# A change to a kernel

A Trainium2 kernel in raw Bass. Each change is traced through the code before it is run; then its result is given, and at the end why.

## The inputs

From the reference program:

~~~python
D_MODEL = 1024
BATCH = 1
SEQ = 1024
DEPTH = 1
DEC_BATCH = 8
DEC_SEQ = 1
PAST_LEN = 8192
PAGE_SIZE = 128
CONV_DIM = D_MODEL // 2
CONV_GROUPS = 8
CONV_WIDTH = 3
N_HEADS = 8
V_HEAD_DIM = (D_MODEL - CONV_DIM) // N_HEADS
QK_NOPE_DIM = 64
QK_ROPE_DIM = 32
Q_RANK = 384
KV_RANK = 256
MIX_DIM = CONV_DIM + N_HEADS * V_HEAD_DIM
IN_DIM = 3 * CONV_DIM + Q_RANK + KV_RANK + QK_ROPE_DIM
D_FF = -(-8 * D_MODEL // 768) * 256
ROPE_THETA = 10000.0
Q_BLOCK = 128
LN_EPS = 1e-5
RMS_EPS = 1e-6
ALPHA = (2 * DEPTH) ** 0.25
BETA = (8 * DEPTH) ** -0.25
SM_SCALE = (QK_NOPE_DIM + QK_ROPE_DIM) ** -0.5
NEG_INF = -1e30
kernel_name = 'hymba_conv_mla_deepnorm_adaln_step'
_drawn_inputs = setup_inputs
def setup_inputs(seed: int = 0) -> dict:
    key = jax.random.key(seed)
    ks = jax.random.split(key, 26)
    f32 = jnp.float32
    n_pages = PAST_LEN // PAGE_SIZE
    n_phys = (5 * DEC_BATCH * n_pages) // 4
    def nrm(k, shape, s):
        return jax.random.normal(k, shape, f32) * s
    page_table = jax.random.permutation(ks[5], n_phys)[:DEC_BATCH * n_pages].reshape(DEC_BATCH, n_pages).astype(jnp.int32)
    return {
        'x_prompt': nrm(ks[0], (BATCH, SEQ, D_MODEL), 1.0),
        'x_sample': nrm(ks[1], (DEC_BATCH, DEC_SEQ, D_MODEL), 1.0),
        'cache_latent': nrm(ks[2], (DEPTH, n_phys, PAGE_SIZE, KV_RANK), 1.0),
        'cache_k_rope': nrm(ks[3], (DEPTH, n_phys, PAGE_SIZE, QK_ROPE_DIM), 1.0),
        'state_conv': nrm(ks[4], (DEPTH, DEC_BATCH, CONV_WIDTH - 1, CONV_DIM), 1.0),
        'page_table': page_table,
        'c_prompt': nrm(ks[6], (BATCH, D_MODEL), 1.0),
        'c_sample': nrm(ks[7], (DEC_BATCH, D_MODEL), 1.0),
        'w_ada': nrm(ks[8], (DEPTH, D_MODEL, 6 * D_MODEL), 0.1 * D_MODEL ** -0.5),
        'b_ada': nrm(ks[9], (DEPTH, 6 * D_MODEL), 0.01),
        'w_in': nrm(ks[10], (DEPTH, D_MODEL, IN_DIM), D_MODEL ** -0.5),
        'conv_w': nrm(ks[11], (DEPTH, CONV_WIDTH, CONV_DIM), CONV_WIDTH ** -0.5),
        'g_q': 1.0 + nrm(ks[12], (DEPTH, Q_RANK), 0.02),
        'g_kv': 1.0 + nrm(ks[13], (DEPTH, KV_RANK), 0.02),
        'w_uq': nrm(ks[14], (DEPTH, Q_RANK, N_HEADS, QK_NOPE_DIM + QK_ROPE_DIM), Q_RANK ** -0.5),
        'w_uk': nrm(ks[15], (DEPTH, KV_RANK, N_HEADS, QK_NOPE_DIM), KV_RANK ** -0.5),
        'w_uv': nrm(ks[16], (DEPTH, KV_RANK, N_HEADS, V_HEAD_DIM), KV_RANK ** -0.5),
        'w_o': nrm(ks[17], (DEPTH, MIX_DIM, D_MODEL), BETA * MIX_DIM ** -0.5),
        'ln1_g': 1.0 + nrm(ks[18], (DEPTH, D_MODEL), 0.02),
        'ln1_b': nrm(ks[19], (DEPTH, D_MODEL), 0.01),
        'w_gate': nrm(ks[20], (DEPTH, D_MODEL, D_FF), D_MODEL ** -0.5),
        'w_up': nrm(ks[21], (DEPTH, D_MODEL, D_FF), D_MODEL ** -0.5),
        'w_down': nrm(ks[22], (DEPTH, D_FF, D_MODEL), BETA * D_FF ** -0.5),
        'ln2_g': 1.0 + nrm(ks[23], (DEPTH, D_MODEL), 0.02),
        'ln2_b': nrm(ks[24], (DEPTH, D_MODEL), 0.01),
    }
def setup_inputs(seed=0):
    import zlib
    import numpy as np
    out = dict(_drawn_inputs(seed))
    spreads = {}
    factors = {'cache_latent': 8.0,
     'cache_k_rope': 8.0,
     'g_q': 8.0,
     'g_kv': 2.703,
     'ln1_g': 2.79,
     'ln1_b': 5.432,
     'ln2_g': 2.904,
     'ln2_b': 5.696}
    for name, (base, spread) in spreads.items():
        noise = np.random.default_rng([zlib.crc32(name.encode()), seed]).standard_normal(out[name].shape)
        drawn = base * np.exp(spread * noise) if base else spread * noise
        out[name] = __import__('jax').numpy.asarray(drawn.astype(out[name].dtype))
    for name, factor in factors.items():
        out[name] = (out[name] * factor).astype(out[name].dtype)
    return out
~~~

## The kernel

This version passes the check below. Parts that the changes do not touch are left out, as marked.

~~~python
from contextlib import ExitStack
import concourse.bass as bass
from concourse import mybir
F32 = mybir.dt.float32
F32R = mybir.dt.float32r
I32 = mybir.dt.int32
U32 = mybir.dt.uint32
ALU = mybir.AluOpType
ACT = mybir.ActivationFunctionType
AX_X = mybir.AxisListType.X
P = 128
D = 1024
KD = D // P
SEQ = 1024
NS = 8
TT = SEQ + NS
CONV = 512
# ... lines 18 to 20 left out
QR, KVR = 384, 256
# ... lines 22 to 30 left out
CH = [(0, 384), (384, 384), (768, TT - 768)]
NEG = -1e30
class Order:
    def __init__(self, eng, sem, base=0):
        self.eng, self.sem, self.base, self.n = eng, sem, base, 0
# ... lines 36 to 39 left out
    def wait(self):
        self.eng.wait_ge(self.sem, self.base + self.n)
    def then(self, ins):
        self.mark(ins).wait()
def wait(eng, sem, value):
    if not isinstance(value, int) or value > 0:
        eng.wait_ge(sem, value)
class Core:
    def __init__(self, nc, ctx):
        self.nc, self.ctx = nc, ctx
        self.stage_sems = []
        self.ps = ctx.enter_context(nc.psum_tensor("ps", [P, 8, 512], F32))
        self.ident = self.sb("ident", [P, P])
        self.modT = self.sb("modT", [P, 6 * KD, NS + 1])
        self.attn_sT = self.sb("attn_sT", [P, KC, NS])
    def sb(self, name, shape, dt=F32):
        return self.ctx.enter_context(self.nc.sbuf_tensor(name, shape, dt))
# ... lines 57 to 59 left out
    def lasting_sem(self, name):
        return self.ctx.enter_context(self.nc.semaphore(name))
# ... lines 62 to 81 left out
def phase_sample(core, io, S):
    nc = core.nc
    with ExitStack() as scope:
        def sb(name, shape, dt=F32):
            return scope.enter_context(nc.sbuf_tensor(name, shape, dt))
        sem = core.sem
        ps, ident, modT = core.ps, core.ident, core.modT
        ring = sb("ring", [P, RING, TOK * KVR])
# ... lines 90 to 185 left out
        with nc.Block() as block:
# ... lines 187 to 221 left out
            def _(pool):
# ... lines 223 to 230 left out
                def join(s):
                    pool.wait_ge(e_out, s + 1)
                    pool.wait_ge(o_out, GPS * (s + 1))
                    acc = o_row[:, s % 2, 0:KVR + 1]
# ... lines 235 to 324 left out
            def _(pe):
# ... lines 326 to 415 left out
                def score(g):
# ... lines 417 to 421 left out
                    for half in range(2):
                        for a in TILES_AT:
                            rows = slice(32 * a, 32 * a + 32)
# ... lines 425 to 428 left out
                    for a in TILES_AT:
                        rows = slice(32 * a, 32 * a + 32)
# ... lines 431 to 623 left out
class DecodeJoin:
    def __init__(self, core, scope, S):
        self.core, self.lat_s, self.s_new, self.last_stored = core, S["lat_s"], S["s_new"], S["last_stored"]
        self.rows_in, self.top_out, self.e_out, self.normed, self.turned, self.oT_out, self.valued, self.done = (
            core.lasting_sem("join_" + n) for n in ("rows_in", "top", "e", "normed", "turned", "oT", "valued", "done"))
        self.order = core.lasting_sem("join_order")
        self.fetches = NS + 2 * H
    def make_room(self, over, w_uv):
        self.w_uv = w_uv
        self.rows, self.lat_rows, self.s_rows, self.m_all, self.m_top, self.e_all, self.fin, self.den, self.oT = over(
            ("o_rows", [NS * H, PARTS, OW], F32), ("lat_rows", [NS * H, KVR], F32), ("s_rows", [NS * H, 1], F32),
            ("m_all", [NS * H, PARTS + 1], F32), ("m_top", [NS * H, 1], F32), ("e_all", [NS * H, PARTS + 1], F32),
            ("o_fin", [NS * H, KVR + 1], F32), ("den", [NS * H, 1], F32), ("oT_s", [P, KV, NS, H], F32))
# ... lines 637 to 644 left out
        order = Order(dve, self.order)
# ... lines 646 to 661 left out
    def turn(self, pe, bank):
        pe.wait_ge(self.normed, 1)
        for k in range(KV):
            last = pe.transpose(self.core.ps[:, bank, k * 64:(k + 1) * 64], self.fin[:, k * P:(k + 1) * P],
                                self.core.ident[0:64, 0:64])
        last.then_inc(self.turned, 1)
# ... lines 668 to 684 left out
def phase_input(core, io, M):
# ... lines 686 to 690 left out
    with ExitStack() as scope:
        def sb(name, shape, dt=F32):
            return scope.enter_context(nc.sbuf_tensor(name, shape, dt))
# ... lines 694 to 721 left out
        projected, sq1, squared, mean, root, normed = (sem(n) for n in (
# ... lines 723 to 741 left out
        NC = 3 * KC
        cols = [(n // 3) * P + CONV * (0, 2, 1)[n % 3] for n in range(NC)]
# ... lines 744 to 762 left out
        with nc.Block() as block:
# ... lines 764 to 810 left out
            def _(pe):
# ... lines 812 to 819 left out
                def turn(t):
                    pe.wait_ge(normed, t + 1)
                    wait(pe, t_lo, t)
                    if t == 0:
                        pe.wait_ge(order_s, 2)
                        pe.wait_ge(us_order, 1)
                    for k in range(KQ):
                        pe.transpose(ps[:, TB, k * P:(k + 1) * P], cn[:, t % 2, k * P:(k + 1) * P], ident[:])
                    for k in range(KV):
                        pe.transpose(ps[:, TB + 1, k * P:(k + 1) * P], cn[:, t % 2, QR + k * P:QR + (k + 1) * P], ident[:])
                    pe.transpose(ps[0:ROPE, TB + 1, 256:384], cn[:, t % 2, QR + KVR:], ident[:]).then_inc(turned, 1)
# ... lines 831 to 844 left out
                def convolve(u):
                    n, c = u // 3, u % 3
                    t0, tn = CH[c]
# ... lines 848 to 885 left out
            def _(act):
# ... lines 887 to 910 left out
                for t in range(NT):
# ... lines 912 to 919 left out
                    act.activation(stat[:, t % 2, 4:6], stat[:, t % 2, 2:4], ACT.Sqrt).then_inc(root, 1)
# ... lines 921 to 930 left out
                for n in range(NC):
# ... lines 932 to 939 left out
                    if n % 3 == 0:
                        for c, (t0, tn) in enumerate(CH):
# ... lines 942 to 944 left out
                            act.activation(hy[:, t0:t0 + tn], ps[:, u % 6, 0:tn], ACT.Copy).then_inc(read, 1)
                    if n % 3 == 2:
                        for c, (t0, tn) in enumerate(CH):
                            v = 3 * (n // 3) + c
                            act.wait_ge(gated, v + 1)
                            act.activation(Mc[:, 0, n // 3, t0:t0 + tn], o32[:, v % 2, 0:tn], ACT.Copy).then_inc(o_hi, 1)
            @block.gpsimd
            def _(pool):
                for n in range(2 * NT):
# ... lines 954 to 956 left out
                    pool.tensor_tensor(at[:, 1], u32[:].rearrange("p (k n) -> p k n", n=P), at[:, 0].bitcast(F32), ALU.subtract).then_inc(u_lo, 1)
# ... lines 958 to 960 left out
            def _(dve):
                order = Order(dve, order_s)
                usorder = Order(dve, us_order)
                def modulate(t, h):
# ... lines 965 to 972 left out
                    dve.tensor_tensor(at, at, shift, ALU.add).then_inc(x_32, 1)
                def low_w(k):
                    dve.wait_ge(wn_hi, k + 1)
                    dve.tensor_tensor(w_nat[1][:, k], wn_raw(k), w_nat[0][:, k].bitcast(F32), ALU.subtract).then_inc(wn_lo, 1)
                def lo(t):
# ... lines 978 to 984 left out
                    dve.tensor_tensor(krT[ROPE * 2:ROPE * 3, 1, tok], ps[0:ROPE, TB + 1, 256:384],
                                      krT[ROPE * 2:ROPE * 3, 0, tok].bitcast(F32), ALU.subtract).then_inc(t_lo, 1)
                def split_lo(j):
# ... lines 988 to 990 left out
                    dve.tensor_tensor(at[:, 1], raw[:, f], at[:, 0].bitcast(F32), ALU.subtract).then_inc(wc_lo, 1)
# ... lines 992 to 1008 left out
                for t in range(NT):
# ... lines 1010 to 1015 left out
                    dve.tensor_scalar(st[:, 3:4], st[:, 1:2], 1.0 / KVR, RMS_EPS, ALU.mult, ALU.add).then_inc(mean, 1)
# ... lines 1017 to 1028 left out
                    dve.wait_ge(root, t + 1)
                    order.then(dve.reciprocal(st[:, 4:6], st[:, 4:6]))
                    order.mark(dve.scalar_tensor_tensor(c[:, 0:QR], ps[:, b, 0:QR], st[:, 4:5], gq[:], ALU.mult, ALU.mult))
                    dve.scalar_tensor_tensor(c[:, QR:QR + KVR], ps[:, b + 1, 0:KVR], st[:, 5:6], gkv[:],
                                             ALU.mult, ALU.mult).then_inc(normed, 1)
# ... lines 1034 to 1049 left out
                for n in range(NC):
# ... lines 1051 to 1070 left out
                    if n % 3 == 2:
                        for c, (t0, tn) in enumerate(CH):
# ... lines 1073 to 1079 left out
                            dve.tensor_tensor(Mc[:, 1, k, t0:t0 + tn], o32[:, v % 2, 0:tn],
                                              Mc[:, 0, k, t0:t0 + tn].bitcast(F32), ALU.subtract).then_inc(o_lo, 1)
                dve.wait_ge(o_lo, 3 * KC)
class FirstHeads:
    def __init__(self, core, ahead):
        w = ahead["qkv_w"]
        self.raw, self.v_raw, self.mask = ahead["qk_raw"], ahead["v_raw"], ahead["mask"]
        self.uk = w[:, 0:2 * KV * P].rearrange("p (a k n) -> p a k n", a=2, n=P)
        self.uq = [w[:, (2 * KV + 2 * KQ * j) * P:(2 * KV + 2 * KQ * (j + 1)) * P].rearrange("p (a k n) -> p a k n", a=2, n=P) for j in range(2)]
        self.uv = w[:, 2 * D:4 * D].rearrange("p (a k n) -> p a k n", a=2, n=H * VD)
        self.uk_raw = self.raw[:, 0:KV * P].rearrange("p (k n) -> p k n", n=P)
        self.uq_raw = [self.raw[:, (KV + KQ * j) * P:(KV + KQ * (j + 1)) * P].rearrange("p (k n) -> p k n", n=P) for j in range(2)]
        self.qk_in, self.hi, self.lo, self.trig_in, self.mask_ok = (
            core.sem("first_" + n) for n in ("qk_in", "hi", "lo", "trig_in", "mask"))
        self.v_in = [core.sem("first_v_in0"), core.sem("first_v_in1")]
        self.parts = [(self.uk, self.uk_raw), (self.uq[0], self.uq_raw[0]), (self.uq[1], self.uq_raw[1])]
    def load(self, sp, io):
        uq_d = io["w_uq"][0].rearrange("(k p) h d -> p k h d", p=P)
        sp.dma_start(self.uk_raw, io["w_uk"][0].rearrange("(k p) h d -> p k (h d)", p=P)[:, :, 0:P]).then_inc(self.qk_in, 16)
        for j in range(2):
            for dst, src in ROTARY_COLUMNS:
                sp.dma_start(self.uq_raw[j][:, :, dst], uq_d[:, :, j, src]).then_inc(self.qk_in, 16)
# ... lines 1102 to 1114 left out
    def split_lo(self, dve, j):
        dve.wait_ge(self.hi, j + 1)
        if j < 3:
            w, raw = self.parts[j]
            dve.tensor_tensor(w[:, 1], raw, w[:, 0].bitcast(F32), ALU.subtract).then_inc(self.lo, 1)
        else:
            dve.tensor_tensor(self.uv[:, 1, j - 3], self.v_raw[:], self.uv[:, 0, j - 3].bitcast(F32), ALU.subtract).then_inc(self.lo, 1)
# ... lines 1122 to 1127 left out
def phase_prompt_attention(core, io, M):
# ... lines 1129 to 1134 left out
    with ExitStack() as scope:
        def sb(name, shape, dt=F32):
            return scope.enter_context(nc.sbuf_tensor(name, shape, dt))
# ... lines 1138 to 1156 left out
        first = M["first"]
# ... lines 1158 to 1194 left out
        BY_ACT = [(k0 == 0) if len(OF_UNIT[u]) == 2 else u % 2 == 0 for u, k0, n in BATCHES]
# ... lines 1196 to 1204 left out
        def copied(eng, b):
            done = sum(on_act == BY_ACT[b] for on_act in BY_ACT[:b + 1])
            eng.wait_ge(pt_act if BY_ACT[b] else pt_dve, done)
# ... lines 1208 to 1213 left out
        with nc.Block() as block:
            @block.sync
            def _(sp):
                uq_d = io["w_uq"][0].rearrange("(k p) h d -> p k h d", p=P)
                uk_d = io["w_uk"][0].rearrange("(k p) h d -> p k (h d)", p=P)
                def load_q(j):
                    for dst, src in ROTARY_COLUMNS:
                        sp.dma_start(uq_raw[:, :, dst], uq_d[:, :, j, src]).then_inc(uq_in[j % 2], 16)
# ... lines 1222 to 1235 left out
            def _(pool):
                def rotary(item):
# ... lines 1238 to 1240 left out
                    pool.tensor_tensor(r1[NOPE:HD], r1[NOPE:HD], r2[NOPE:HD], ALU.add).then_inc(r_sum, 1)
                    pool.wait_ge(r_hi, count(item))
                    pool.tensor_tensor(at[:, 1], r1[NOPE:HD], at[:, 0].bitcast(F32), ALU.subtract).then_inc(r_lo, 1)
                def out_lo(k):
# ... lines 1245 to 1248 left out
                    pool.tensor_tensor(at[:, 1], o32[:], at[:, 0].bitcast(F32), ALU.subtract).then_inc(a_lo, 1)
# ... lines 1250 to 1356 left out
            def _(pe):
# ... lines 1358 to 1366 left out
                def project(item):
# ... lines 1368 to 1370 left out
                    if kind == "q":
                        pe.wait_ge(*((uq_lo, i - 1) if i > 1 else (first.lo, 3)))
                        left = [[uq_of(i)[:, hl, k] for hl in range(2)] for k in range(KQ)]
                        right = [[cqT[:, hl, k, c * 512:(c + 1) * 512] for hl in range(2)] for k in range(KQ)]
                    if kind == "k":
                        pe.wait_ge(*((uk_lo, i) if i else (first.lo, 3)))
                        left = [[uk_of(i)[:, hl, k] for hl in range(2)] for k in range(KV)]
                        right = [[latT[:, hl, k, c * 512:(c + 1) * 512] for hl in range(2)] for k in range(KV)]
                    if kind == "v":
                        pe.wait_ge(first.lo, 5)
# ... lines 1381 to 1410 left out
                def turn(u):
                    pe.wait_ge(exp_out, u + 1)
                    for b in OF_UNIT[u]:
                        k0, n = BATCHES[b][1:]
                        if b >= 2:
                            copied(pe, b - 2)
                        emptied(TURN + b % 2)
                        for j in range(n):
                            last = pe.transpose(ps[:, TURN + b % 2, j * P:(j + 1) * P],
                                                prob[:, u % 2, (k0 + j) * P:(k0 + j + 1) * P], ident[:])
                        last.then_inc(turned, 1)
# ... lines 1422 to 1444 left out
                pe.wait_ge(M["join"].done, 2)
# ... lines 1446 to 1463 left out
            def _(dve):
                order = Order(dve, sample_set)
                def split_q(j):
                    dve.wait_ge(uq_hi, j - 1)
                    dve.tensor_tensor(uq2[:, j % 2, 1], uq_raw, uq2[:, j % 2, 0].bitcast(F32), ALU.subtract).then_inc(uq_lo, 1)
                def split_k(i):
                    dve.wait_ge(uk_hi, i)
                    dve.tensor_tensor(uk2[:, 1], uk, uk2[:, 0].bitcast(F32), ALU.subtract).then_inc(uk_lo, 1)
# ... lines 1472 to 1492 left out
                def inverse(k):
                    dve.wait_ge(exp_out, 4 * k + 4)
                    dve.reciprocal(sums[:, 4 * k:4 * k + 4], sums[:, 4 * k:4 * k + 4]).then_inc(inv_out, 1)
# ... lines 1496 to 1509 left out
                dve.wait_ge(first.mask_ok, 2)
                dve.tensor_copy(mask_r[:], first.mask[:]).then_inc(const_set, 1)
                dve.wait_ge(first.trig_in, 16)
# ... lines 1513 to 1516 left out
                for n in range(STEPS):
# ... lines 1518 to 1534 left out
                    if n == 12:
                        dve.wait_ge(const_late, 2)
                        order.then(dve.tensor_copy(Ma[:, 0, :, SEQ:], core.attn_sT[:]))
                        order.then(dve.tensor_tensor(Ma[:, 1, :, SEQ:], core.attn_sT[:], Ma[:, 0, :, SEQ:].bitcast(F32), ALU.subtract))
                dve.wait_ge(a_lo, NU // 4)
# ... lines 1540 to 1549 stand in the diff
        self.b = sb(name + "_b", [P, D])
        self.st = sb(name + "_st", [P, nb, 2, 6])
        self.mv = sb(name + "_mv", [P, nb, 5])
        self.g_d, self.b_d = g, b
        s = lambda n: core.sem(f"{name}_{n}")
        self.gb_in, self.x_in, self.turned = s("gb_in"), [s(f"x_in{j}") for j in range(nb)], s("turned")
        self.summed, self.var, self.root_out, self.normed = s("summed"), s("var"), s("root"), s("normed")
        self.scaled, self.done, self.order = s("scaled"), s("done"), s("order")
        self.recip, self.factored, self.scaled_dve = s("recip"), s("factored"), s("scaled_dve")
        self.done_dve = s("done_dve")
    def load_gb(self, eng):
# ... lines 1561 to 1571 stand in the diff
            last = pe.transpose(self.core.ps[0:rows, self.banks[t % nk] + m // 4, (m % 4) * P:(m % 4 + 1) * P],
# ... lines 1573 to 1579 stand in the diff
        dve.wait_ge(self.x_in[s], 16 * (t // self.nb + 1))
        if freed:
            freed(dve, t)
        dve.scalar_tensor_tensor(y, self.x[0:rows, s], ALPHA,
                                 self.core.ps[0:rows, b:b + 2, :].rearrange("p b n -> p (b n)"),
                                 ALU.mult, ALU.add).then_inc(self.summed, 1)
        dve.wait_ge(self.summed, t + 1)
        for h in range(2):
            last = dve.bn_stats(st[:, h], y[:, h * 512:(h + 1) * 512])
        last.then_inc(self.order, 1)
        dve.wait_ge(self.order, 2 * t + 1)
        dve.bn_aggr(mv[:, 0:2], st.rearrange("p a b -> p (a b)")).then_inc(self.order, 1)
# ... lines 1592 to 1613 stand in the diff
        freed(dve, t)
        dve.scalar_tensor_tensor(self.y[0:rows, s], self.x[0:rows, s], ALPHA,
# ... lines 1616 to 1622 stand in the diff
            last = dve.bn_stats(st[:, h], y[:, h * 512:(h + 1) * 512])
        last.then_inc(self.order, 1)
        dve.wait_ge(self.order, 2 * t + 1)
# ... lines 1626 to 1646 stand in the diff
    def __init__(self, core):
        sb = core.nc.sbuf_tensor
        with ExitStack() as here:
            self.cq = here.enter_context(sb("wo_in_cq", [P, 2 * KQ, 2, 512], F32R))
            self.lat = here.enter_context(sb("wo_in_lat", [P, 4, 512], F32R))
            self.raw = here.enter_context(sb("wo_head_raw", [P, 2, KD * P], F32))
        self.w_in = [core.lasting_sem("head_in0"), core.lasting_sem("head_in1")]
        self.hi, self.lo = core.lasting_sem("head_hi"), core.lasting_sem("head_lo")
# ... lines 1655 to 1670 left out
    def split_lo(self, dve, m):
        dve.wait_ge(self.hi, m + 1)
        dve.tensor_tensor(self.at(m, 1), self.raw_of(m), self.at(m, 0).bitcast(F32), ALU.subtract).then_inc(self.lo, 1)
    def products(self, pe, X, ps, m, ks):
        t0, tn = CH[0]
        for k in ks:
            for i, (a, x) in enumerate(split_passes([self.w(m, hl, k) for hl in range(2)], [X(hl, k)[:, t0:t0 + tn] for hl in range(2)])):
                last = pe.matmul(ps[:, self.BANKS[m], 0:tn], a, x, start=k == 0 and i == 0, stop=k == KD - 1 and i == 2)
        return last
def phase_output_ffn(core, io, M):
    nc = core.nc
    ps, ident, modT = core.ps, core.ident, core.modT
    sem = core.sem
    X, Xh, head = M["X"], M["Xh"], M["head"]
# ... lines 1685 to 1690 stand in the diff
        with ExitStack() as s:
            wo = f32(s, "wo_hl", [P, KD, 2, KD, P], F32R)
            yT = f32(s, "yT", [P, 2, KD, 384])
            tiles = dict(ln1_y=f32(s, "ln1_y", [P, 3, D]))
            us = f32(s, "u2_s", [P, KD, NS])
            tiles["ln1_st"] = f32(s, "ln1_st", [P, 3, 2, 6])
            tiles["ln1_mv"] = f32(s, "ln1_mv", [P, 3, 5])
# ... lines 1698 to 1702 left out
            tiles["ln1_x"] = f32(s, "ln1_x", [P, 3, D])
            tiles["ln1_g"], tiles["ln1_b"] = f32(s, "ln1_g", [P, D]), f32(s, "ln1_b", [P, D])
        w = f32(outer, "wf_hl", [P, 2, 2, 2, KD, P], F32R)
        wd = f32(outer, "wd_hl", [P, 2, 2, D], F32R)
        hid = f32(outer, "hid", [P, 2, 2, TT], F32R)
        gate, h32 = f32(outer, "gate", [P, 2, 384]), f32(outer, "h32", [P, 2, 384])
        acc = f32(outer, "acc", [P, KD, TT])
        with ExitStack() as s:
# ... lines 1711 to 1720 stand in the diff
        x1_stored = [sem(f"x1_stored{j}") for j in range(3)]
        cs_turned, cs_out, cs_stored, us_order = sem("cs_turned"), sem("cs_out"), sem("cs_stored"), sem("us2_order")
        wo_d = io["w_o"][0].rearrange("(k p) (m n) -> m p k n", p=P, n=P)
# ... lines 1724 to 1749 left out
        def freed(dve, t):
            if t >= 3:
                dve.wait_ge(stored[t % 3], 16 * (t // 3))
        with nc.Block() as block:
            @block.sync
            def _(sp):
                def body(i):
                    for s in range(2):
                        n = i * 2 + s
                        gu_done, d_done = (x if isinstance(i, int) else sp.to_reg(x) for x in (n * 2 - 2, n - 1))
                        cols = bass.ds(n * P, P)
                        for j, d in enumerate((wg_d, wu_d)):
# ... lines 1762 to 1764 left out
                            sp.dma_start(raw[:, s, j], d[:, :, cols]).then_inc(gu_in[s], 16)
# ... lines 1766 to 1782 left out
                for t in range(9):
                    rows = TILES[t][1]
                    norm1.wait_done(sp, t)
                    sp.dma_start(io["x1_scratch"][t * P:t * P + rows, :], norm1.y[0:rows, t % 3]).then_inc(x1_stored[t % 3], 16)
                    if t + 3 < 9:
                        norm1.load_x(sp, t + 3)
                    if t == 6:
                        sp.wait_ge(norm1.summed, 9)
# ... lines 1791 to 1798 left out
                sp.wait_ge(d_lo, NF)
                norm.load_x(sp, 0)
                norm.load_gb(sp)
# ... lines 1802 to 1811 stand in the diff
                for j in range(3):
                    sp.wait_ge(stored[j], 48)
# ... lines 1814 to 1822 stand in the diff
                    rows = TILES[t][1]
                    if what == "z":
                        if t % 3 == 0:
# ... lines 1826 to 1830 left out
                        t0 = t * P - CH[t // 3][0]
                        norm1.turn(pe, t, lambda m: y_at(t // 3)[:, m, t0:t0 + rows])
                    else:
                        norm1.wait_done(pe, t)
                        if t < 6:
                            wait(pe, u_lo, 2 * t)
                        elif t < 8:
                            pe.wait_ge(norm1.summed, t + 2)
# ... lines 1839 to 1846 left out
                def gate_up(g, bank, s, c):
                    t0, tn = CH[c]
# ... lines 1849 to 1855 left out
                def down_sum(c, q):
                    t0, tn = CH[c]
                    m, j = q % KD, 0
                    for s in range(2):
                        for a, x in split_passes([wd[:, s, hl, m * P:(m + 1) * P] for hl in range(2)],
                                                 [hid[:, s, hl, t0:t0 + tn] for hl in range(2)]):
# ... lines 1862 to 1864 left out
                def body(i):
# ... lines 1866 to 1873 left out
                    for c in range(3):
                        pe.wait_ge(h_lo, i * 6 + 4 + c)
                        for q in range(8 * c, 8 * c + 8):
# ... lines 1877 to 1888 stand in the diff
                pe.wait_ge(gated, 1)
                for k in range(KC):
                    last = pe.transpose(ps[0:2 + NS, 7, k * P:(k + 1) * P], kept[:, k], ident[:])
                last.then_inc(cs_turned, 1)
                for c, (t0, tn) in enumerate(CH):
                    for m in range(HEAD if c == 0 else 0, KD):
# ... lines 1895 to 1899 left out
                        for k in range(KD):
                            for a, x in split_passes([head.w(m, hl, k) if m < HEAD else wo[:, m, hl, k] for hl in range(2)],
                                                     [X(hl, k)[:, t0:t0 + tn] for hl in range(2)]):
# ... lines 1903 to 1934 left out
                for c in range(3):
# ... lines 1936 to 1948 left out
                    if c:
                        turn_z(3 * c - 1)
                        pe.wait_ge(norm.summed, 3 * c)
# ... lines 1952 to 1960 left out
            def _(act):
# ... lines 1962 to 1979 left out
                def hidden(at, b, s, c, before, reused=None):
                    t0, tn = CH[c]
# ... lines 1982 to 1988 left out
                    act.activation(hid[:, s, 0, t0:t0 + tn], h32[:, b, 0:tn], ACT.Copy).then_inc(h_hi, 1)
                def body(i):
                    for s in range(2):
# ... lines 1992 to 1997 left out
                            split_gu(0, i + 2)
                        act.wait_ge(d_in[s], i * 16 + 16)
                        act.wait_ge(down, i * 24)
# ... lines 2001 to 2010 stand in the diff
                def normal(t):
                    norm.root(act, t)
                    norm.scale(act, t)
                late = []
                for c, (t0, tn) in enumerate(CH):
                    for m in range(KD):
# ... lines 2017 to 2021 left out
                        if c == 2:
                            if m == 0:
                                act.wait_ge(norm1.turned, 3)
# ... lines 2025 to 2056 left out
                for c in range(3):
                    if c:
                        gate_z(c - 1)
# ... lines 2060 to 2065 left out
                            split_d(s)
                    else:
                        norm.root(act, 3 * c - 3)
                    hidden(at + 1, 1, 1, c, True, (LAST - 1) * 24 + 8 * (c + 1))
# ... lines 2070 to 2079 stand in the diff
                def event(what, t):
                    if what == "z":
                        norm1.stats(dve, t, freed1)
                        norm1.factors(dve, t)
                    elif t < 8:
                        for h in range(2):
                            dve.wait_ge(back, 2 * t + h + 1)
                            order_u.then(dve.tensor_tensor(four(t, h), four(t, h), factor(4, h), ALU.mult))
                            dve.tensor_tensor(four(t, h), four(t, h), factor(3, h), ALU.add).then_inc(u_32, 1)
                        for h in range(2):
                            dve.wait_ge(u_hi, 2 * t + h + 1)
                            dve.tensor_tensor(Xh[h][:, 1, :, t * P:(t + 1) * P], four(t, h),
                                              Xh[h][:, 0, :, t * P:(t + 1) * P].bitcast(F32), ALU.subtract).then_inc(u_lo, 1)
                    else:
                        for h in range(2):
# ... lines 2095 to 2100 left out
                            dve.tensor_tensor(Xh[h][:, 1, :, SEQ:], part, Xh[h][:, 0, :, SEQ:].bitcast(F32),
                                              ALU.subtract).then_inc(u_lo, 1)
                def split_lo(s, n):
                    for j in range(2):
                        dve.wait_ge(gu_hi, n * 2 + j + 1)
                        dve.tensor_tensor(w[:, s, j, 1], raw[:, s, j], w[:, s, j, 0].bitcast(F32), ALU.subtract).then_inc(gu_lo, 1)
                def split_d(s, n):
                    dve.wait_ge(d_hi, n + 1)
                    dve.tensor_tensor(wd[:, s, 1], raw_d[:, s], wd[:, s, 0].bitcast(F32), ALU.subtract).then_inc(d_lo, 1)
                def hidden(at, b, s, c, before):
                    t0, tn = CH[c]
# ... lines 2112 to 2117 left out
                    dve.tensor_tensor(hid[:, s, 1, t0:t0 + tn], h32[:, b, 0:tn],
                                      hid[:, s, 0, t0:t0 + tn].bitcast(F32), ALU.subtract).then_inc(h_lo, 1)
                def add(base, q):
                    t0, tn = CH[q // KD]
# ... lines 2122 to 2125 left out
                    dve.tensor_tensor(at, ps[:, 4 + q % 4, 0:tn], at, ALU.add).then_inc(added, 1)
# ... lines 2127 to 2137 left out
                for m in range(HEAD, KD):
                    dve.wait_ge(w_hi, m - HEAD + 1)
                    dve.tensor_tensor(wo[:, m, 1], wo_raw[:, m % 2], wo[:, m, 0].bitcast(F32), ALU.subtract).then_inc(w_lo, 1)
# ... lines 2141 to 2169 left out
                for q in range(24):
                    t0, tn = CH[q // KD]
                    dve.wait_ge(down, q + 1)
                    dve.tensor_copy(acc[:, q % KD, t0:t0 + tn], ps[:, 4 + q % 4, 0:tn]).then_inc(added, 1)
# ... lines 2174 to 2176 left out
                for c in range(3):
# ... lines 2178 to 2183 left out
                    else:
                        norm.sum(dve, t, freed)
                        norm.sum(dve, t + 1, freed)
                        norm.moments(dve, t)
                    hidden(at + 1, 1, 1, c, True)
                    if c:
                        norm.factors(dve, t)
                        norm.sum(dve, t + 2, freed)
                    for m in range(KD):
                        add(LAST * 24, 8 * c + m)
                        if c and m in (1, 4):
                            norm.moments(dve, t + (1 if m == 1 else 2))
                        if c and m in (2, 5):
# ... lines 2197 to 2209 stand in the diff
        io["o_scratch"] = nc.dram_tensor("o_scratch", [NS, PARTS, H, OW], F32, kind="Internal").ap()
        new_token = dict(lat_s=core.sb("lat_s", [NS, KVR]), s_new=core.sb("s_new", [NS, H]),
                         last_stored=core.lasting_sem("last_stored"))
        ahead = dict(x_in=[core.lasting_sem(f"ahead_x{t}") for t in range(2)], wn_in=[core.lasting_sem(f"ahead_w{t}") for t in range(2)])
        with ExitStack() as below:
            for name, cols in (("mix", 2 * 2 * KC * TT), ("kept", KC * (2 + NS)), ("cq_lat", 2 * (KQ + KV) * SEQ),
                               ("u", 2 * KD * TT), ("state_conv_T", KC * NS * 2 + KC * 3)):
                below.enter_context(nc.sbuf_tensor(name + "_below", [P, cols], F32))
            ahead["x_nat"] = below.enter_context(nc.sbuf_tensor("x_nat", [P, 2, D], F32))
            ahead["wn_raw"] = below.enter_context(nc.sbuf_tensor("wn_raw", [P, 2, NAT], F32))
        decode_scope = ExitStack()
        with decode_scope:
            def sb(name, shape, dt=F32):
                return decode_scope.enter_context(nc.sbuf_tensor(name, shape, dt))
            S = dict(new_token, ahead=ahead, kr_s=sb("kr_s", [NS, ROPE]),
# ... lines 2225 to 2230 left out
def prompt(core, io, new_token, ahead):
    nc = core.nc
    io["x1_scratch"] = nc.dram_tensor("x1_scratch", [TT, D], F32, kind="Internal").ap()
    with ExitStack() as behind:
# ... lines 2235 to 2237 left out
        ahead["qkv_w"] = behind.enter_context(nc.sbuf_tensor("qkv_w", [P, 4 * D], F32R))
        ahead["qk_raw"] = behind.enter_context(nc.sbuf_tensor("qk_raw", [P, D], F32))
        ahead["mask"] = behind.enter_context(nc.sbuf_tensor("mask", [P, P], F32))
# ... lines 2241 to 2243 left out
        ahead["v_raw"] = behind.enter_context(nc.sbuf_tensor("v_raw", [P, H * VD], F32))
    Mc, Ma = core.sb("mix_conv", [P, 2, KC, TT], F32R), core.sb("mix_attn", [P, 2, KC, TT], F32R)
    c_flat, a_flat = (m[:].rearrange("p a k t -> p (a k t)") for m in (Mc, Ma))
    M = dict(ahead=ahead, wn_in_Mc=wn_in_Mc, wn_in_Ma=wn_in_Ma, Mc=Mc, Ma=Ma, Xh=(Mc, Ma), X=lambda hl, k: (Mc, Ma)[k // KC][:, hl, k % KC, :],
# ... lines 2248 to 2250 left out
    with ExitStack() as scope:
        def sb(name, shape, dt=F32):
            return scope.enter_context(nc.sbuf_tensor(name, shape, dt))
        M["head"] = OutputHead(core)
        M["cqT"], M["latT"] = sb("cqT_hl", [P, 2, KQ, SEQ], F32R), sb("latT_hl", [P, 2, KV, SEQ], F32R)
        with ExitStack() as inner:
            M["U"] = inner.enter_context(nc.sbuf_tensor("U", [P, 2, KD, TT], F32R))
            M["stateT"] = inner.enter_context(nc.sbuf_tensor("stateT", [P, KC, NS, 2], F32))
            M["convT"] = inner.enter_context(nc.sbuf_tensor("convT", [P, KC, 3], F32))
# ... lines 2260 to 2286 left out
    arrays, io = {}, {}
    for name, a in given.items():
        arrays[f"in_{name}"] = a
        io[name] = nc.dram_tensor(f"in_{name}", a.shape, mybir.dt.from_np(a.dtype), kind="ExternalInput").ap()
    for name, shape in _OUTS:
        io[name] = nc.dram_tensor(f"out_{name}", shape, F32, kind="ExternalOutput").ap()
# ... lines 2293 to 2295 left out
~~~

## The check

Each version is built for the chip and then run in the instruction-level simulator with its race detector on. The run must end, and the outputs must be finite and agree with the reference within bounds. A version can fail by a data race, a semaphore race, a deadlock, NaN or inf, wrong values, a read of memory that it has not written, or a refusal by the build. The simulator fills memory that was never written with NaN and refuses most reads of bytes that still belong to an earlier tile.

## Change 1, to the kernel above

~~~diff
--- before.py
+++ after.py
@@ -1540,10 +1540,10 @@
 TILES = [(t, P) for t in range(SEQ // P)] + [(SEQ // P, NS)]
 CHT = [[0, 1, 2], [3, 4, 5], [6, 7, 8]]
 class Norm:
-    def __init__(self, core, sb, name, x_rows, g, b, banks, buffers, pool_cols):
+    def __init__(self, core, sb, name, x_rows, g, b, banks, buffers, tiles):
         self.core, self.banks, self.x_rows = core, banks, x_rows
         self.nb = nb = buffers
-        self.pool_cols = pool_cols
+        self.tiles = tiles
         self.x = sb(name + "_x", [P, nb, D])
         self.y = sb(name + "_y", [P, nb, D])
         self.g = sb(name + "_g", [P, D])
@@ -1561,11 +1561,11 @@
         eng.dma_start(self.g[:], self.g_d.partition_broadcast(P)).then_inc(self.gb_in, 16)
         eng.dma_start(self.b[:], self.b_d.partition_broadcast(P)).then_inc(self.gb_in, 16)
     def load_x(self, eng, t):
-        rows = TILES[t][1]
+        rows = self.tiles[t][1]
         wait(eng, self.summed, t - self.nb + 1)
         eng.dma_start(self.x[0:rows, t % self.nb], self.x_rows(t)).then_inc(self.x_in[t % self.nb], 16)
     def turn(self, pe, t, zT):
-        rows = TILES[t][1]
+        rows = self.tiles[t][1]
         nk = len(self.banks)
         wait(pe, self.summed, t - nk + 1)
         for m in range(KD):
@@ -1573,7 +1573,7 @@
                                 zT(m), self.core.ident[:])
         last.then_inc(self.turned, 1)
     def stats(self, dve, t, freed=None):
-        rows, s = TILES[t][1], t % self.nb
+        rows, s = self.tiles[t][1], t % self.nb
         b = self.banks[t % len(self.banks)]
         y, st, mv = self.y[0:rows, s], self.st[0:rows, s], self.mv[0:rows, s]
         dve.wait_ge(self.turned, t + 1)
@@ -1592,22 +1592,22 @@
         dve.wait_ge(self.order, 2 * t + 2)
         dve.tensor_scalar(mv[:, 2:3], mv[:, 1:2], LN_EPS, None, ALU.add).then_inc(self.var, 1)
     def root(self, act, t):
-        rows, mv = TILES[t][1], self.mv[0:TILES[t][1], t % self.nb]
+        rows, mv = self.tiles[t][1], self.mv[0:self.tiles[t][1], t % self.nb]
         act.wait_ge(self.var, t + 1)
         act.activation(mv[:, 3:4], mv[:, 2:3], ACT.Sqrt).then_inc(self.root_out, 1)
     def factors(self, dve, t):
-        mv = self.mv[0:TILES[t][1], t % self.nb]
+        mv = self.mv[0:self.tiles[t][1], t % self.nb]
         dve.wait_ge(self.root_out, t + 1)
         dve.reciprocal(mv[:, 3:4], mv[:, 3:4]).then_inc(self.recip, 1)
         dve.wait_ge(self.recip, t + 1)
         dve.tensor_scalar(mv[:, 4:5], mv[:, 0:1], mv[:, 3:4], -1.0, ALU.mult, ALU.mult).then_inc(self.factored, 1)
     def scale(self, act, t):
-        rows, s = TILES[t][1], t % self.nb
+        rows, s = self.tiles[t][1], t % self.nb
         y, mv = self.y[0:rows, s], self.mv[0:rows, s]
         act.wait_ge(self.factored, t + 1)
         act.activation(y, y, ACT.Identity, bias=mv[:, 4:5], scale=mv[:, 3:4]).then_inc(self.normed, 1)
     def sum(self, dve, t, freed):
-        rows, s = TILES[t][1], t % self.nb
+        rows, s = self.tiles[t][1], t % self.nb
         b = self.banks[t % len(self.banks)]
         dve.wait_ge(self.turned, t + 1)
         dve.wait_ge(self.x_in[s], 16 * (t // self.nb + 1))
@@ -1616,7 +1616,7 @@
                                  self.core.ps[0:rows, b:b + 2, :].rearrange("p b n -> p (b n)"),
                                  ALU.mult, ALU.add).then_inc(self.summed, 1)
     def moments(self, dve, t):
-        rows, s = TILES[t][1], t % self.nb
+        rows, s = self.tiles[t][1], t % self.nb
         y, st, mv = self.y[0:rows, s], self.st[0:rows, s], self.mv[0:rows, s]
         dve.wait_ge(self.summed, t + 1)
         for h in range(2):
@@ -1626,21 +1626,27 @@
         dve.bn_aggr(mv[:, 0:2], st.rearrange("p a b -> p (a b)")).then_inc(self.order, 1)
         dve.wait_ge(self.order, 2 * t + 2)
         dve.tensor_scalar(mv[:, 2:3], mv[:, 1:2], LN_EPS, None, ALU.add).then_inc(self.var, 1)
-    def affine(self, eng, t, on_pool, cols=None, first=0):
-        rows, s = TILES[t][1], t % self.nb
-        cols = slice(0, cols or self.pool_cols) if on_pool else slice(self.pool_cols, D)
-        scaled, done = (self.scaled, self.done) if on_pool else (self.scaled_dve, self.done_dve)
-        y = self.y[0:rows, s, cols]
-        if t == first:
-            eng.wait_ge(self.gb_in, 32)
-        eng.wait_ge(self.normed, t + 1)
-        eng.tensor_tensor(y, y, self.g[0:rows, cols], ALU.mult).then_inc(scaled, 1)
-        eng.wait_ge(scaled, t - first + 1)
-        eng.tensor_tensor(y, y, self.b[0:rows, cols], ALU.add).then_inc(done, 1)
+    def affine(self, pool, t):
+        rows, s = self.tiles[t][1], t % self.nb
+        y = self.y[0:rows, s]
+        if t == 0:
+            pool.wait_ge(self.gb_in, 32)
+        pool.wait_ge(self.normed, t + 1)
+        pool.tensor_tensor(y, y, self.g[0:rows], ALU.mult).then_inc(self.scaled, 1)
+        pool.wait_ge(self.scaled, t + 1)
+        pool.tensor_tensor(y, y, self.b[0:rows], ALU.add).then_inc(self.done, 1)
+    def affine_from_moments(self, dve, t, k):
+        rows, s = self.tiles[t][1], t % self.nb
+        y, mv = self.y[0:rows, s], self.mv[0:rows, s]
+        dve.wait_ge(self.gb_in, 32)
+        dve.scalar_tensor_tensor(y, y, mv[:, 0:1], self.g[0:rows], ALU.subtract, ALU.mult).then_inc(self.scaled_dve, 1)
+        dve.wait_ge(self.root_out, t + 1)
+        dve.reciprocal(mv[:, 3:4], mv[:, 3:4]).then_inc(self.recip, 1)
+        dve.wait_ge(self.recip, t + 1)
+        dve.wait_ge(self.scaled_dve, k)
+        dve.scalar_tensor_tensor(y, y, mv[:, 3:4], self.b[0:rows], ALU.mult, ALU.add).then_inc(self.done_dve, 1)
     def wait_done(self, eng, t):
         eng.wait_ge(self.done, t + 1)
-        if self.pool_cols < D:
-            eng.wait_ge(self.done_dve, t + 1)
 class OutputHead:
     PARTS_OF_W = 4
     BANKS = (7, 0, 1, 2)
@@ -1685,6 +1691,8 @@
     HEAD = head.PARTS_OF_W
     NF = FF // P
     LAST = NF // 2 - 1
+    TILES2 = TILES[0:6] + [TILES[8], TILES[6], TILES[7]]
+    ON_POOL = 7
     with ExitStack() as outer:
         def f32(scope, name, shape, dt=F32):
             return scope.enter_context(nc.sbuf_tensor(name, shape, dt))
@@ -1711,10 +1719,10 @@
             raw, raw_d = f32(s, "wf_raw", [P, 2, 2, KD, P]), f32(s, "wd_raw", [P, 2, D])
         def x_rows(t):
             return io["x_prompt"][0, t * P:(t + 1) * P, :] if t < 8 else io["x_sample"].rearrange("b s d -> (b s) d")
-        norm1 = Norm(core, lambda name, shape: tiles[name], "ln1", x_rows, io["ln1_g"][0], io["ln1_b"][0], (4, 6), 3, D)
+        norm1 = Norm(core, lambda name, shape: tiles[name], "ln1", x_rows, io["ln1_g"][0], io["ln1_b"][0], (4, 6), 3, TILES)
         norm = Norm(core, lambda name, shape: f32(outer, name, shape), "ln2",
-                    lambda t: io["x1_scratch"][t * P:t * P + TILES[t][1], :],
-                    io["ln2_g"][0], io["ln2_b"][0], (4, 6), 3, 768)
+                    lambda t: io["x1_scratch"][TILES2[t][0] * P:TILES2[t][0] * P + TILES2[t][1], :],
+                    io["ln2_g"][0], io["ln2_b"][0], (4, 6), 3, TILES2)
         w_in_s = [sem("wo_in0"), sem("wo_in1")]
         w_hi, w_lo, summed, gated, gated_s = (sem("wo_" + n) for n in ("hi", "lo", "summed", "gated", "gated_s"))
         back, u_order, u_32, u_hi, u_lo = (sem("u2_" + n) for n in ("back", "order", "32", "hi", "lo"))
@@ -1802,10 +1810,12 @@
                 norm.load_x(sp, 1)
                 norm.load_x(sp, 2)
                 for t in range(9):
-                    rows = TILES[t][1]
-                    dst = io["y_prompt"][0, t * P:(t + 1) * P, :] if t < 8 else io["y_sample"].rearrange("b s d -> (b s) d")
-                    sp.wait_ge(norm.done, t + 1)
-                    wait(sp, norm.done_dve, t - 5)
+                    t0, rows = TILES2[t][0] * P, TILES2[t][1]
+                    dst = io["y_prompt"][0, t0:t0 + rows, :] if t0 < SEQ else io["y_sample"].rearrange("b s d -> (b s) d")
+                    if t < ON_POOL:
+                        sp.wait_ge(norm.done, t + 1)
+                    else:
+                        sp.wait_ge(norm.done_dve, t - ON_POOL + 1)
                     sp.dma_start(dst, norm.y[0:rows, t % 3]).then_inc(stored[t % 3], 16)
                     if t + 3 < 9:
                         norm.load_x(sp, t + 3)
@@ -1814,9 +1824,9 @@
             @block.gpsimd
             def _(pool):
                 for t in range(9):
-                    norm1.affine(pool, t, True)
-                for t in range(9):
-                    norm.affine(pool, t, True, cols=D if t < 6 else 768)
+                    norm1.affine(pool, t)
+                for t in range(ON_POOL):
+                    norm.affine(pool, t)
             @block.tensor
             def _(pe):
                 def event(what, t):
@@ -1877,12 +1887,12 @@
                             pe.wait_ge(added, i * 24 + q - 3)
                             down_sum(c, q)
                 def turn_z(t):
-                    rows = TILES[t][1]
-                    if t == 8:
+                    t0, rows = TILES2[t][0] * P, TILES2[t][1]
+                    if t0 == SEQ:
                         pe.wait_ge(zs_gated, 1)
                     else:
                         pe.wait_ge(z_gated, 8 * (t // 3 + 1))
-                    norm.turn(pe, t, lambda m: acc[:, m, t * P:t * P + rows])
+                    norm.turn(pe, t, lambda m: acc[:, m, t0:t0 + rows])
                 pe.wait_ge(*M["attention_done"])
                 for m in range(HEAD):
                     head.products(pe, X, ps, m, range(KC, KD)).then_inc(summed, 1)
@@ -2001,10 +2011,10 @@
                         split_d(s)
                         for c in range(3):
                             hidden(n * 3 + c, (s * 3 + c) % 2, s, c, True, (i - 1) * 24 + 8 * (c + 1))
-                def gate_z(c):
+                def gate_z(c, ms=range(KD)):
                     t0, tn = CH[c]
                     n = min(tn, SEQ - t0)
-                    for m in range(KD):
+                    for m in ms:
                         act.wait_ge(added, LAST * 24 + 8 * c + m + 1)
                         act.activation(acc[:, m, t0:t0 + n], acc[:, m, t0:t0 + n], ACT.Copy,
                                        scale=modT[:, 5 * KD + m, NS:NS + 1]).then_inc(z_gated, 1)
@@ -2070,10 +2080,13 @@
                     if c:
                         norm.scale(act, 3 * c - 3)
                         normal(3 * c - 2)
+                        if c == 2:
+                            gate_z(2, range(0, 4))
                         normal(3 * c - 1)
-                gate_z(2)
-                for t in CHT[2]:
-                    normal(t)
+                gate_z(2, range(4, KD))
+                normal(6)
+                norm.root(act, 7)
+                norm.root(act, 8)
             @block.vector
             def _(dve):
                 order, order_u = Order(dve, us_order), Order(dve, u_order)
@@ -2197,13 +2210,15 @@
                             norm.factors(dve, t + (1 if m == 2 else 2))
                 dve.wait_ge(added, LAST * 24 + 24)
                 dve.tensor_tensor(acc[:, :, SEQ:], acc[:, :, SEQ:], modT[:, 5 * KD:, 0:NS], ALU.mult).then_inc(zs_gated, 1)
-                for t in CHT[2]:
-                    norm.sum(dve, t, freed)
-                    norm.moments(dve, t)
-                    norm.factors(dve, t)
-                    if t > 6:
-                        norm.affine(dve, t - 1, False, first=6)
-                norm.affine(dve, 8, False, first=6)
+                norm.sum(dve, 6, freed)
+                norm.moments(dve, 6)
+                norm.sum(dve, 7, freed)
+                norm.factors(dve, 6)
+                norm.moments(dve, 7)
+                norm.affine_from_moments(dve, 7, 1)
+                norm.sum(dve, 8, freed)
+                norm.moments(dve, 8)
+                norm.affine_from_moments(dve, 8, 2)
 def build(nc, io):
     with ExitStack() as ctx:
         core = Core(nc, ctx)
~~~

### Trace

1. Hunks in order.
 - `Norm.__init__`: `pool_cols` becomes `tiles`. `load_x`, `turn`, `stats`, `root`, `factors`, `scale`, `sum`, `moments` take `rows` from `self.tiles`.
 - `affine` becomes full width on gpsimd. New `affine_from_moments` on vector uses y, mv, g, b and `scaled_dve`, `recip`, `done_dve`. `wait_done` drops the `done_dve` wait.
 - `TILES2` puts tile 8 at position 6, tile 6 at 7, tile 7 at 8. `ON_POOL = 7`.
 - `norm1` gets `TILES`; `norm` gets `TILES2` and reordered x1_scratch rows.
 - SP: store destinations and waits. Pool: 9 affines, then 7.
 - PE: `turn_z` columns and gate wait.
 - ACT: `gate_z` takes `ms`; four gates of chunk 2 move ahead of `normal(5)`; the tail ends with two roots.
 - DVE: new tail.

2. Is the mapping consistent? Positions 0..5 are unchanged.
 - Position 6 is (8, 8): x rows 1024:1032, acc columns 1024:1032, and `y_sample`, since `t0 < SEQ` is false.
 - Position 7 is (6, 128): x rows 768:896, acc 768:896, `y_prompt` 768:896.
 - Position 8 is (7, 128): 896:1024 throughout.
 Each output row is stored once. Slots are t%3 = 0, 1, 2 and all methods use the position, so x, y, st and mv agree. Position 6 reads only 8 rows of slot 0, those that were loaded and turned.

3. x loads. `load_x(6)` waits `summed` 4, `load_x(7)` 5, `load_x(8)` 6, so each slot has had its previous reader. `sum` waits `x_in[s]` at 48 for all three positions, which is three DMAs of 16 per slot. The x1_stored waits stand in left-out lines. The printed tail loop has no such wait around the loads, so whatever orders scratch reads stands before that loop; the reorder there only swaps rows among late loads.

4. `turn_z(6)` now waits only `zs_gated` 1, where the first chunk-2 turn used to wait `z_gated` 24. Can its banks still be busy? `norm.turn` uses `banks[6 % 2]`, so banks 4 and 5, last used by down sums q=20 and 21. `zs_gated` comes from a DVE op after `dve.wait_ge(added, LAST * 24 + 24)`, so all bank reads are complete. Its data, acc[:, :, 1024:], is written by exactly that op. `summed` 5 covers sum(4), the previous norm user of bank 4.
 `turn_z(7)`: `z_gated` 8*(2+1)=24, `summed` 6, banks 6/7. `turn_z(8)`: `z_gated` 24, `summed` 7, banks 4/5 after sum(6). sum(7) reads banks 6/7 meanwhile, a different pair. The calls of the last three turns are in left-out lines.

5. Count of `z_gated`: 8 from gate_z(0), 8 from gate_z(1), 4+4 from the split, total 24. Can the early four satisfy the wait for 16 wrongly? ACT issues gate_z(1) first, at `if c: gate_z(c - 1)`, and its queue is strict FIFO; 16 is reached by the sixteenth gate only.
 The early gates write acc[:, m, 768:1024], and `n = min(264, 256) = 256` leaves the sample columns to DVE. turn_z(3..5) read columns below 768. The add for the same m is covered by `added` LAST*24+16+m+1.

6. Does the inserted gate make a cycle at c=2? With t=3, `normal(4)` needs var 5 and factored 5, given by DVE after m=1 and m=2. Gates 0..3 need `added` through m=3. DVE reaches m=3 without needing root(5); `moments(5)` follows m=4, `factors(5)` follows m=5 and waits `root_out` 6. ACT supplies that in `normal(5)` after the m=3 gate. PE needs `added` from DVE to keep producing, and DVE is not held before m=5. Gates 4..7 come after `normal(5)`, and DVE then passes m=5 through m=7. The order is acyclic.

7. DVE tail by hand.
 - sum(6): `turned` 7, `freed` stored[0] 32 (positions 0, 3), gives summed 7.
 - moments(6): order 13, 14, var 7.
 - sum(7): turned 8, stored[1] 32, summed 8.
 - factors(6): root_out 7 from ACT `normal(6)`, recip 7, factored 7; ACT scale(6) gives normed 7.
 - moments(7): wait summed 8; order 15, then 16; var 8.
 sum(7) between moments(6) and factors(6) touches slot 1 only. sum(7) needs turn_z(7), hence gates 4..7, which ACT issues before `normal(6)`; no cycle. Stored[1] 32 needs pool affine(4), whose normed 5 is long past.

8. `affine_from_moments(7, 1)`: y and mean. Is y safe to overwrite in place? bn_stats read it, and `order` 15 was waited; bn_aggr's mean was covered by the `order` 16 wait. `scaled_dve` goes to 1. ACT `root(7)` waits var 8 and writes mv[:,3:4], giving root_out 8; ACT neither reads nor writes y at this position. Reciprocal: recip was 7 from factors(0..6), becomes 8, and `t + 1` is 8. `scaled_dve` 1 is waited before y is read again. done_dve is 1.
 Position 8: sum waits turned 9 and stored[2] 32, then order 17/18, var 9, root_out 9, recip 9, scaled_dve 2, done_dve 2. Every value meets its count. The explicit waits matter, as the Trainium skill's VectorE page says the DRAIN does not make a same-engine read-after-write safe, and a [P,1] scalar is the named case; mean and reciprocal each have one.

9. Arithmetic: `(y - mean) * g`, then `* rstd + b`. Operand order is that of the existing `scalar_tensor_tensor(y, x, ALPHA, ps, mult, add)`: in0 op0 scalar op1 in1. It equals the old scale, g, b chain. Operands are SBUF fp32 starting at partition 0, so the quadrants match. `gb_in` 32 is waited on DVE.

10. mv reuse: root(7) writes column 3 of slot 1, last used by ACT scale(4) and by DVE factors(4), which signalled `factored`. DVE's reciprocal(7) follows stored[1] 32, which follows done 5 and normed 5. mv[:,0:2] has no ACT reader. This hazard is covered by the chain through `freed`.

11. Pool and SP. The removed DVE half for positions 6..8 took the waits `normed` 7..9 with it. Pool affine(6) waits normed 7 and does all 1024 columns; positions 7 and 8 need none. `scaled` and `done` reach t+1 on each trip. SP waits done 1..7, then done_dve 1 and 2; the totals are 7 and 2. The final `stored[j]` 48 is three stores per slot. `norm1.affine` was already full width with `pool_cols` D, and `norm1.done_dve` was never waited on. All is balanced.

12. Weighing: no fault was found. The riskiest new access is PE's early turn of position 6 into banks 4/5, closed by `dve.wait_ge(added, LAST * 24 + 24)` before `zs_gated`; next is the in-place y update, closed by the `order`, `recip` and `scaled_dve` waits. The remaining doubt is left-out lines that might depend on the old tile order. The forecast is a pass.

Verdict before the run: it passes the check (chance of passing: 92 in 100).

### Result

The version passed the check. It also gave the right result on a Trainium2 chip.

## Why change 1 passed

A near version failed with a data race:

~~~text
RaceCondition: Single-core race (core 0)
WRITE(out_y_prompt) without proper synchronization with prior op WRITE(out_y_prompt) that updates y_stored0 to 16, but this WRITE only waited on y_stored0 >= 0. Both are SDMA packets (numbered per (queue, engine) ring, over the whole run, in the order their producers registered them): prior is packets on HWDGE queue of SP (qSPDynamicHW) engines 0,1,2,3,4,5,6,7,8,9,10,11,12,13,14,15 (#269 on engine 0); current is packets on HWDGE queue of SP (qSPDynamicHW) engines 0,1,2,3,4,5,6,7,8,9,10,11,12,13,14,15 (#271 on engine 0): the two DMAs spray these bytes over their engines differently (or the simu [cut]
[cut]
~~~

From that version to this one:

~~~diff
--- before.py
+++ after.py
@@ -1722,5 +1722,5 @@
         norm1 = Norm(core, lambda name, shape: tiles[name], "ln1", x_rows, io["ln1_g"][0], io["ln1_b"][0], (4, 6), 3, TILES)
         norm = Norm(core, lambda name, shape: f32(outer, name, shape), "ln2",
-                    lambda t: io["x1_scratch"][TILES2[t][0]:TILES2[t][0] + TILES2[t][1], :],
+                    lambda t: io["x1_scratch"][TILES2[t][0] * P:TILES2[t][0] * P + TILES2[t][1], :],
                     io["ln2_g"][0], io["ln2_b"][0], (4, 6), 3, TILES2)
         w_in_s = [sem("wo_in0"), sem("wo_in1")]
@@ -1811,5 +1811,5 @@
                 norm.load_x(sp, 2)
                 for t in range(9):
-                    t0, rows = TILES2[t]
+                    t0, rows = TILES2[t][0] * P, TILES2[t][1]
                     dst = io["y_prompt"][0, t0:t0 + rows, :] if t0 < SEQ else io["y_sample"].rearrange("b s d -> (b s) d")
                     if t < ON_POOL:
@@ -1888,5 +1888,5 @@
                             down_sum(c, q)
                 def turn_z(t):
-                    t0, rows = TILES2[t]
+                    t0, rows = TILES2[t][0] * P, TILES2[t][1]
                     if t0 == SEQ:
                         pe.wait_ge(zs_gated, 1)
~~~

The easiest place to break was the move from a tile's position to its place in memory. `TILES2` holds pairs such as (0, 128) and (8, 8): a tile index and a row count, not a row offset. Positions 6, 7, 8 hold tiles 8, 6, 7. With `t0, rows = TILES2[t][0] * P, TILES2[t][1]` the stores cover rows 0:128, 128:256 and so on up to 896:1024, plus `y_sample` for `t0` = 1024. Every destination is disjoint, so as far as their destinations go the SP stores need no order among themselves.

The near version used `t0, rows = TILES2[t]`. Its first two stores would cover `y_prompt` rows 0:128 and 1:129, with no wait on the first store's completion. The message names two writes of `out_y_prompt`, the prior one raising `y_stored0` to 16, so it is position 0's store; the other is likely position 1's. The rule comes from a skill page: a DMA's write is ordered after an earlier DMA's write by waiting on the earlier one's full completion count, not by sharing a queue.

By the code, `t0` there is at most 8, so `y_sample` would never be stored and `turn_z` would never wait on `zs_gated`; x1 rows and `acc` columns would be wrong too. Those effects were not run to a result, as the race stopped first.

The new vector tail holds through its `order`, `recip`, `scaled_dve` and `freed` waits.

The trace in hindsight. Step 2 decided the addressing: it turned each `TILES2` entry into rows and columns and found that "Each output row is stored once", which is what the near version breaks. Steps 7 and 8 closed the new vector tail: order 15 to 18, recip 8 and 9, scaled_dve 1 and 2, all recounted. Step 3, on the x1_stored waits, and step 4, on where the last three `turn_z` calls stand, rested on left-out lines; the pass settles both for the simulator, and the chip run gave the right result. Step 12's doubt about hidden dependence on the old tile order is settled likewise.

To carry over. When a change reorders tiles through a table of (index, rows) pairs, check at every use that the index is scaled to a row offset, and write out the first two and the last destination ranges: overlapping DMA stores on one queue need a completion wait, disjoint ones do not.
